# A change to a kernel

A Trainium2 kernel in Tile for eight cores. Each change is traced through the code before it is run; then its result is given, and at the end why.

## The inputs

From the reference program:

~~~python
D_MODEL = 2048
BATCH = 1
SEQ = 1024
DEPTH = 1
D_MIX = D_MODEL
POOL_WIDTH = D_MIX // 2
N_POOL_GROUPS = 4
POOL_GROUP_WIDTH = POOL_WIDTH // N_POOL_GROUPS
POOL_WINDOWS = (2, 4, 8, 16)
ATTN_WIDTH = D_MIX - POOL_WIDTH
HEAD_DIM = 128
N_HEADS = ATTN_WIDTH // HEAD_DIM
N_KV_HEADS = 2
HEAD_GROUP = N_HEADS // N_KV_HEADS
IDX_HEADS = 16
IDX_DIM = 64
TOPK_MAX = 256
ATTN_BLOCK = 128
N_BUCKETS = 32
MAX_DISTANCE = 128
N_GROUPS = 4
EXPERTS_PER_GROUP = 8
N_EXPERTS = N_GROUPS * EXPERTS_PER_GROUP
TOPK_EXPERTS = 2
D_EXPERT = D_MODEL // 4
MOE_BLOCK = 128
EPS = 1e-6
NEG_INF = -1e30
P_IN = (POOL_WIDTH + N_HEADS * HEAD_DIM + 2 * N_KV_HEADS * HEAD_DIM
        + IDX_HEADS * IDX_DIM + IDX_DIM + IDX_HEADS)
kernel_name = "hybrid_pool_dsa_hmoe_block"
_drawn_inputs = setup_float32
def setup_float32(seed: int = 0) -> dict:
    key = jax.random.key(0)
    ks = jax.random.split(key, 20)
    f32 = jnp.float32
    nrm = lambda k, shape, sc: jax.random.normal(k, shape, f32) * sc
    return {
        "x": nrm(ks[0], (BATCH, SEQ, D_MODEL), 1.0),
        "c": nrm(ks[1], (BATCH, D_MODEL), 1.0),
        "w_ada": nrm(ks[2], (DEPTH, D_MODEL, 6 * D_MODEL), 0.5 * D_MODEL ** -0.5),
        "b_ada": nrm(ks[3], (DEPTH, 6 * D_MODEL), 0.02),
        "g_mix": 1.0 + nrm(ks[4], (DEPTH, D_MODEL), 0.05),
        "w_in": nrm(ks[5], (DEPTH, D_MODEL, P_IN), D_MODEL ** -0.5),
        "w_pool": nrm(ks[6], (DEPTH, N_POOL_GROUPS, POOL_GROUP_WIDTH, POOL_GROUP_WIDTH), POOL_GROUP_WIDTH ** -0.5),
        "pool_scale": 1.0 + nrm(ks[7], (DEPTH, POOL_WIDTH), 0.1),
        "rel_bias": nrm(ks[8], (N_BUCKETS, N_HEADS), 0.5),
        "w_out": nrm(ks[9], (DEPTH, D_MIX, D_MODEL), D_MIX ** -0.5),
        "g_ffn": 1.0 + nrm(ks[10], (DEPTH, D_MODEL), 0.05),
        "w_group": nrm(ks[11], (DEPTH, D_MODEL, N_GROUPS), D_MODEL ** -0.5),
        "b_group": nrm(ks[12], (DEPTH, N_GROUPS), 0.01),
        "w_router": nrm(ks[13], (DEPTH, D_MODEL, N_EXPERTS), D_MODEL ** -0.5),
        "b_router": nrm(ks[14], (DEPTH, N_EXPERTS), 0.01),
        "w_gate": nrm(ks[15], (DEPTH, N_EXPERTS, D_MODEL, D_EXPERT), D_MODEL ** -0.5),
        "w_up": nrm(ks[16], (DEPTH, N_EXPERTS, D_MODEL, D_EXPERT), D_MODEL ** -0.5),
        "w_down": nrm(ks[17], (DEPTH, N_EXPERTS, D_EXPERT, D_MODEL), D_EXPERT ** -0.5),
        "g_final": 1.0 + nrm(ks[18], (D_MODEL,), 0.05),
    }
def setup_float32(seed=0):
    import zlib
    import numpy as np
    out = dict(_drawn_inputs(seed))
    spreads = {}
    factors = {'g_mix': 3.957, 'rel_bias': 4.409, 'g_ffn': 3.101, 'b_group': 8.0, 'b_router': 8.0}
    for name, (base, spread) in spreads.items():
        noise = np.random.default_rng([zlib.crc32(name.encode()), seed]).standard_normal(out[name].shape)
        drawn = base * np.exp(spread * noise) if base else spread * noise
        out[name] = __import__('jax').numpy.asarray(drawn.astype(out[name].dtype))
    for name, factor in factors.items():
        out[name] = (out[name] * factor).astype(out[name].dtype)
    return out
def setup_inputs():
    return {k: jnp.asarray(v).astype(jnp.bfloat16) for k, v in setup_float32(0).items()}
~~~

## The kernel

This version passes the check below. Parts that the changes do not touch are left out, as marked.

~~~python
import math
from contextlib import ExitStack
import numpy as np
import ml_dtypes
import concourse.bass as bass
from concourse import mybir
from concourse.kernels.custom_comms.mesh import (
    tile_mesh_allgather_device,
    tile_mesh_alltoall_device,
)
BF = mybir.dt.bfloat16
F32 = mybir.dt.float32
F16 = mybir.dt.float16
U32 = mybir.dt.uint32
I32 = mybir.dt.int32
ALU = mybir.AluOpType
ACT = mybir.ActivationFunctionType
X = mybir.AxisListType.X
bf16 = ml_dtypes.bfloat16
RG = [list(range(8))]
CORES = ("core_a", "core_b", "hbm")
EPS = 1e-6
NEG = -1e30
TOPK = 256
N_BISECT = 14
DBG = None
def input_shard_spec():
    return {
        "x": (None, CORES, None),
        "c": (None, CORES),
        "w_ada": (None, CORES, None),
        "w_gate": (None, CORES, None, None),
        "w_up": (None, CORES, None, None),
        "w_down": (None, CORES, None, None),
    }
def _bucket_onehot():
    d = np.maximum(1023 - np.arange(2048), 0)
    rf = np.maximum(d, 1).astype(np.float32)
    large = 16 + (np.log(rf / np.float32(16)) / np.float32(math.log(8.0)) * np.float32(16)).astype(np.int32)
    large = np.minimum(large, 31)
    b = np.where(d < 16, d, large)
    return (np.arange(32)[:, None] == b[None, :]).astype(bf16)
def _pool_tables():
    tab = np.zeros((8, 128, 4, 3, 128), np.float32)
    t = np.arange(128)
    for pid in range(8):
        for g, w in enumerate((2, 4, 8, 16)):
            cnt = np.minimum(128 * pid + t + 1, w).astype(np.float32)
            inv = (np.float32(1) / cnt).astype(np.float32)
            win = (t[:, None] <= t[None, :]) & (t[:, None] > t[None, :] - w)
            W = (win * inv[None, :] - np.eye(128, dtype=np.float32))[::-1]
            Wh = W.astype(bf16).astype(np.float32)
            tab[pid, :, g, 0] = Wh
            tab[pid, :, g, 1] = W - Wh
            if pid > 0:
                rel = -1 - np.arange(16)
                P = (rel[:, None] > t[None, :] - w) * inv[None, :]
                tab[pid, 16 * (pid - 1):16 * pid, g, 2] = P
    return tab.reshape(8, 128, 4 * 3 * 128).astype(bf16)
def kernel(tc, ins, outs):
    with tc.manual_schedule(engines={mybir.EngineType.PE, mybir.EngineType.SP}):
        emit(tc, ins, outs)
def emit(tc, ins, outs):
    nc = tc.nc
    V, S, PE, G, SP = nc.vector, nc.scalar, nc.tensor, nc.gpsimd, nc.sync
# ... lines 66 to 78 left out
    d_pid = nc.inline_tensor(pidt, name="k_pid")
    pid = nc.partition_id()
    def dbg(name, ap):
        if DBG is None:
            return
        t = nc.dram_tensor("dbg_" + name, list(ap.shape), ap.dtype)
        G.dma_start(out=t[:], in_=ap)
    def after(inst, *deps):
        for d in deps:
            tc.add_manual_dep(inst.ins, d.ins.name, mybir.DependencyInfo(
                mybir.DependencyClass.Sync, mybir.DependencyReason.DATA), reason="issue order")
        return inst
    with tc.sbuf_pool(name="w", bufs=5) as wp, tc.sbuf_pool(name="p", bufs=1) as pool, ExitStack() as late, \
            tc.psum_pool(name="ps", bufs=2) as psb, tc.psum_pool(name="ps2", bufs=4) as pss, \
            tc.tile_pool(name="dr", bufs=1, space=bass.MemoryType.DRAM) as dr:
        def T(shape, dt, name, bufs=1, tag=None):
            return pool.tile(shape, dt, name=name, tag=tag or name, bufs=bufs)
# ... lines 96 to 99 left out
        def A1(shape, dt, name, bufs=1, tag=None):
            return pool1.tile(shape, dt, name=name, tag=tag or name, bufs=bufs)
        def A(shape, dt, name, bufs=1, tag=None):
            return cur[0].tile(shape, dt, name=name, tag=tag or name, bufs=bufs)
        def f4k(shape, dt, name):
            return A1(shape, dt, name, bufs=4, tag="f4k")
        def W(name, second=False):
            return wpools[1 if second else 0].tile([128, 8192], BF, name=name, tag="w")
        def PB(name, shape=(128, 1024), dt=F32):
            return psb.tile(list(shape), dt, name=name, tag="big")
        def PS(name, shape=(128, 512), dt=F32):
            return pss.tile(list(shape), dt, name=name, tag="sm")
        stream = []
        def bulk(out, in_, *deps):
            d = SP.dma_start(out=out, in_=in_)
            if len(stream) >= 2:
                after(d, stream[-2])
            after(d, *deps)
            stream.append(d)
            return d
        def bulk2(out, in_, n, *deps, first=()):
            h = n // 4
            for i in range(4):
                bulk(out[:, i * h:(i + 1) * h], in_[:, i * h:(i + 1) * h], *(first if i == 0 else deps if i == 3 else ()))
        cT = T([128, 2], BF, "cT")
        S.dma_start(out=cT[:], in_=ins["c"][0].rearrange("(k p) -> p k", p=128), allow_slow_non_contiguous=True)
        xb = T([128, 2048], BF, "xb")
        xb_dma = SP.dma_start(out=xb[:], in_=ins["x"][0])
        pidc = T([128, 288], F32, "pidc")
        S.dma_start(out=pidc[:], in_=d_pid[bass.ds(pid, 1)].rearrange("o p f -> (o p) f"))
        identf, antif = pidc[:, 32:160], pidc[:, 160:288]
        bias_rows = T([128, 128], BF, "bias_rows")
        G.dma_start(out=bias_rows[0:96, :], in_=ins["b_ada"][0].rearrange("(r f) -> r f", f=128))
        G.dma_start(out=bias_rows[96:112, :], in_=ins["g_mix"][0].rearrange("(r f) -> r f", f=128))
        G.dma_start(out=bias_rows[112:128, :], in_=ins["g_ffn"][0].rearrange("(r f) -> r f", f=128))
        cb = T([128, 512], BF, "cb")
        S.dma_start(out=cb[:], in_=d_cbf[:])
        ident, J, triu_t, ones_t = (cb[:, i * 128:(i + 1) * 128] for i in range(4))
        wa = {}
        def load_ada(s, *deps):
            t = W(f"wada{s}")
            wv = t[:].rearrange("p (h k n) -> p h k n", h=2, k=2)
            src = ins["w_ada"][0].rearrange("(k p) n -> p k n", p=128)
            for h in range(4):
                c0 = s * 4096 + h * 1024
                bulk(wv[:, h // 2, :, (h % 2) * 1024:(h % 2 + 1) * 1024], src[:, :, c0:c0 + 1024], *(deps if h == 2 else ()))
            wa[s] = wv
        load_ada(0, xb_dma)
        def win_chunk(name, c0, n, *deps):
            t = W(name)
            v = t[:, 0:16 * n].rearrange("p (k n) -> p k n", k=16)
            bulk2(v, ins["w_in"][0].rearrange("(k p) n -> p k n", p=128)[:, :, c0:c0 + n], 16, *deps)
            return v
        cf = T([128, 2], F32, "cf")
        V.tensor_copy(out=cf[:], in_=cT[:])
        ce = T([128, 2], F32, "ce")
        V.tensor_scalar(out=ce[:], in0=cf[:], scalar1=-1.0, scalar2=80.0, op0=ALU.mult, op1=ALU.min)
        S.activation(out=ce[:], in_=ce[:], func=ACT.Exp)
        V.tensor_scalar(out=ce[:], in0=ce[:], scalar1=1.0, scalar2=None, op0=ALU.add)
        V.reciprocal(out=ce[:], in_=ce[:])
        sil = T([128, 2], F32, "sil")
        V.tensor_tensor(out=sil[:], in0=cf[:], in1=ce[:], op=ALU.mult)
        silb = T([128, 2, 2], BF, "silb")
        V.tensor_copy(out=silb[:, :, 0], in_=sil[:])
        V.tensor_tensor(out=silb[:, :, 1], in0=sil[:], in1=silb[:, :, 0], op=ALU.subtract)
        modT = T([128, 96], F32, "modT")
        def mod_section(slot0, nslots, mid=None):
            n = nslots * 32
            src = T([128, n], F32, f"mod_src{slot0}")
            for s in range(slot0, slot0 + nslots):
                ps = PB(f"ps_mod{s}", (128, 64))
                for ct in range(32):
                    for k in range(2):
                        PE.matmul(ps[:, 2 * ct:2 * ct + 2],
                                  lhsT=wa[s][:, ct // 16, k, (ct % 16) * 128:(ct % 16 + 1) * 128],
                                  rhs=silb[:, k, :], start=(k == 0), stop=(k == 1))
                last = V.tensor_reduce(out=src[:, (s - slot0) * 32:(s - slot0 + 1) * 32],
                                       in_=ps[:].rearrange("p (c two) -> p c two", two=2), axis=X, op=ALU.add)
                yield
            allp = A1([128, 8, n], F32, f"mod_all{slot0}", tag="mod_all")
            c0 = slot0 * 32
            tile_mesh_allgather_device(tc, allp[:], src[:], "R p f -> S p R f", replica_groups=RG, stream="mod")
            if mid is not None:
                mid()
            yield last
            V.tensor_reduce(out=modT[:, c0:c0 + n], in_=allp[:].rearrange("p r c -> p c r"), axis=X, op=ALU.add)
            V.tensor_tensor(out=modT[:, c0:c0 + n], in0=modT[:, c0:c0 + n], in1=bT[:, c0:c0 + n], op=ALU.add)
        def bias_columns():
            psT = PS("ps_bias", (128, 128), BF)
            PE.transpose(psT[:], bias_rows[:], ident)
            V.tensor_copy(out=bT[:], in_=psT[:])
        bT = T([128, 128], F32, "bT")
        def rsqrt(ss, name, steps=3):
            v = T([128, 1], F32, f"v_{name}")
            y = T([128, 1], F32, f"r_{name}")
            t = T([128, 1], F32, f"t_{name}")
            V.tensor_scalar(out=v[:], in0=ss, scalar1=1.0 / 2048, scalar2=EPS, op0=ALU.mult, op1=ALU.add)
            V.tensor_scalar(out=t[:].bitcast(I32), in0=v[:].bitcast(I32), scalar1=1, scalar2=None,
                            op0=ALU.logical_shift_right)
            V.tensor_scalar(out=y[:].bitcast(I32), in0=t[:].bitcast(I32), scalar1=-1.0, scalar2=float(0x5f3759df),
                            op0=ALU.mult, op1=ALU.add)
            V.tensor_scalar(out=v[:], in0=v[:], scalar1=-0.5, scalar2=None, op0=ALU.mult)
            for _ in range(steps):
                V.tensor_scalar(out=t[:], in0=y[:], scalar1=y[:], scalar2=v[:], op0=ALU.mult, op1=ALU.mult)
                V.scalar_tensor_tensor(out=y[:], in0=t[:], scalar=1.5, in1=y[:], op0=ALU.add, op1=ALU.mult)
            return y
        def warm(n):
            ps = PB("ps_warm", (128, 512))
            for i in range(n):
                PE.matmul(ps[:], lhsT=cb[:, 0:128], rhs=cb[:], start=(i == 0), stop=(i == n - 1))
        m0 = mod_section(0, 1, bias_columns)
        next(m0)
        mod0 = next(m0)
        xn_t = W("xn")
        xn = xn_t[:].bitcast(F32)[:, 0:2048]
        ss1 = T([128, 1], F32, "ss1")
        S.activation(out=xn, in_=xb[:], func=ACT.Square, accum_out=ss1[:])
        r1 = rsqrt(ss1[:], "1")
        for i in range(2):
            V.tensor_scalar(out=xn[:, i * 1024:(i + 1) * 1024], in0=xb[:, i * 1024:(i + 1) * 1024], scalar1=r1[:],
                            scalar2=None, op0=ALU.mult)
        hhi = A1([128, 16, 128], BF, "hhi")
        hlo = A1([128, 16, 128], BF, "hlo")
        xts = []
        for q in range(0, 16, 4):
            ps = PS(f"ps_h{q}")
            for j in range(4):
                PE.transpose(ps[:, j * 128:(j + 1) * 128], xn[:, (q + j) * 128:(q + j + 1) * 128], antif)
            xts.append(ps)
        warm(9)
        next(m0, None)
        sh1 = modT[:, 0:16]
        a1 = T([128, 16], F32, "a1")
        V.scalar_tensor_tensor(out=a1[:], in0=modT[:, 16:32], scalar=1.0, in1=bT[:, 96:112], op0=ALU.add, op1=ALU.mult)
        for q in range(0, 16, 4):
# ... lines 235 to 244 left out
            G.tensor_tensor(out=hlo[:, q:q + 4, :].rearrange("p a b -> p (a b)"), in0=hf, in1=hv, op=ALU.subtract)
        def proj_steps(ps, wv, n, act_t, cut=16, cs=slice(None)):
            order = [(t, k) for ks in (range(cut), range(cut, 16)) for t in act_t for k in ks]
            for i, (t, k) in enumerate(order):
                PE.matmul(ps[:, 0:n], lhsT=t[:, k, :], rhs=wv[:, k, cs], start=(i == 0), stop=(i == 31))
                yield
        def proj(wv, n, psname, act_t=(hhi, hlo)):
            ps = PS(psname)
            for _ in proj_steps(ps, wv, n, act_t):
                pass
            return ps
        d_win = ins["w_in"][0].rearrange("(k p) n -> p k n", p=128)
        wB_t = A1([128, 16, 80], BF, "winB", tag="oh")
        bulk(wB_t[:], d_win[:, :, 3584:3664])
# ... lines 259 to 265 left out
        for q in range(4):
            t = W(f"wout{q}")
            wv = t[:].rearrange("p (k n) -> p k n", k=16)
            bulk2(wv, ins["w_out"][0].rearrange("(k p) n -> p k n", p=128)[:, :, q * 512:(q + 1) * 512], 16)
            wouts.append(wv)
        zer = T([128, 512], BF, "zer")
        G.memset(zer[:], 0.0)
        d_T = []
        def zero_table(*deps):
            t = dr.tile([1152, 512], BF, name=f"d_T{len(d_T)}")
            bulk(t[:].rearrange("(a p) f -> p a f", p=128), zer[:].unsqueeze(1).to_broadcast([128, 9, 512]), *deps)
            d_T.append(t)
        for q in range(3):
            zero_table()
        psC0 = PS("psC0")
        c0_steps = proj_steps(psC0, wC[0], 512, (hhi, hlo))
        for _ in range(16):
# ... lines 283 to 286 left out
        S.copy(out=kif[:, 64:144], in_=psB[:, 0:80])
        wi = kif[:, 128:144]
        for _ in range(8):
# ... lines 290 to 293 left out
        S.copy(out=payi[:, 0:128], in_=psKi[:])
        V.tensor_tensor(out=payi[:, 128:256], in0=psKi[:], in1=payi[:, 0:128], op=ALU.subtract)
        kvi = A1([128, 8, 256], BF, "kvi", tag="kvi")
        tile_mesh_allgather_device(tc, kvi[:], payi[:], "R p f -> S p R f", replica_groups=RG, stream="kvi")
        for _ in c0_steps:
            pass
        oh = A1([32, 1152], BF, "oh", tag="oh")
        after(G.dma_start(out=oh[:], in_=d_oh[:, bass.ds(896 - 128 * pid, 1152)]), kif_i)
        relb = T([32, 8], BF, "relb")
        after(G.dma_start(out=relb[:], in_=ins["rel_bias"][:]), kif_i)
        poolw = A1([128, 4, 3, 128], BF, "poolw")
        after(G.dma_start(out=poolw[:].rearrange("p a b c -> p (a b c)"),
                          in_=d_pool[bass.ds(pid, 1)].rearrange("o p f -> (o p) f")), kif_i)
        wpool = A1([128, 4, 2, 256], BF, "wpool")
        after(G.dma_start(out=wpool[:], in_=ins["w_pool"][0].rearrange("g (k p) d -> p g k d", p=128)), kif_i)
        psc_r = T([8, 128], BF, "psc_r")
        after(G.dma_start(out=psc_r[:], in_=ins["pool_scale"][0].rearrange("(r f) -> r f", f=128)), kif_i)
        wr = T([128, 16, 36], BF, "wr")
        after(G.dma_start(out=wr[:, :, 0:4], in_=ins["w_group"][0].rearrange("(k p) n -> p k n", p=128),
                          allow_slow_non_contiguous=True), kif_i)
        after(G.dma_start(out=wr[:, :, 4:36], in_=ins["w_router"][0].rearrange("(k p) n -> p k n", p=128),
                          allow_slow_non_contiguous=True), kif_i)
        rbb = T([128, 36], BF, "rbb")
        after(G.dma_start(out=rbb[:, 0:4], in_=ins["b_group"][0:1, :].to_broadcast([128, 4])), kif_i)
        after(G.dma_start(out=rbb[:, 4:36], in_=ins["b_router"][0:1, :].to_broadcast([128, 32])), kif_i)
        qin = f4k([128, 16, 2, 64], BF, "qin")
        qiT = A1([128, 16, 128], BF, "qiT")
        def qi_evac(ps, half):
            pv = ps[:].rearrange("p (h d) -> p h d", h=8)
            S.copy(out=qin[:, half * 8:half * 8 + 8, 0, :], in_=pv)
            V.tensor_tensor(out=qin[:, half * 8:half * 8 + 8, 1, :], in0=pv,
                            in1=qin[:, half * 8:half * 8 + 8, 0, :], op=ALU.subtract)
        def qi_transposes(half):
            q = half * 8
            ps = PS(f"psqi{q}", (128, 1024), BF)
            for j in range(8):
                PE.transpose(ps[:, j * 128:(j + 1) * 128], qin[:, q + j].rearrange("p a b -> p (a b)"), ident)
            S.copy(out=qiT[:, q:q + 8, :].rearrange("p a b -> p (a b)"), in_=ps[:])
# ... lines 332 to 334 left out
        S.activation(out=awi[:], in_=wi, func=ACT.Abs)
        S.activation(out=swi[:], in_=wi, func=ACT.Sign)
# ... lines 337 to 342 left out
        def lo_of(dst, ps, hv, name):
            t = A1([128, 512], F32, name, tag="uf", bufs=2)
            S.copy(out=t[:], in_=ps)
            G.tensor_tensor(out=dst, in0=t[:], in1=hv, op=ALU.subtract)
# ... lines 347 to 401 left out
        d_g = dr.tile([8, 1152], BF, name="d_g")
        d_halo_s = dr.tile([16, 2048], BF, name="d_halo_s")
        d_halo = dr.tile([128, 2048], BF, name="d_halo")
        a2 = T([128, 16], F32, "a2")
        sh2 = modT[:, 48:64]
        d_gt = dr.tile([1, 2048], F32, name="d_gt")
# ... lines 408 to 410 left out
        def late_mod():
            V.scalar_tensor_tensor(out=a2[:], in0=modT[:, 64:80], scalar=1.0, in1=bT[:, 112:128], op0=ALU.add, op1=ALU.mult)
            psg = PS("ps_gt", (16, 128))
            PE.transpose(psg[:], modT[:, 32:48], identf)
            gtr = T([16, 128], F32, "gtr")
            V.tensor_copy(out=gtr[:], in_=psg[:])
            G.dma_start(out=d_gt[0].rearrange("(r f) -> r f", f=128), in_=gtr[:])
            wrf = f4k([128, 16, 36], F32, "wrf")
            V.tensor_tensor(out=wrf[:], in0=wr[:], in1=a2[:].unsqueeze(2).to_broadcast([128, 16, 36]), op=ALU.mult)
            S.copy(out=wrs[:, 0], in_=wrf[:])
            V.tensor_tensor(out=wrs[:, 1], in0=wrf[:], in1=wrs[:, 0], op=ALU.subtract)
            V.tensor_copy(out=g2b[:, 0], in_=modT[:, 80:96])
            V.tensor_tensor(out=g2b[:, 1], in0=modT[:, 80:96], in1=g2b[:, 0], op=ALU.subtract)
            shb = T([128, 2, 16], BF, "shb")
            V.tensor_copy(out=shb[:, 0], in_=sh2)
            V.tensor_tensor(out=shb[:, 1], in0=sh2, in1=shb[:, 0], op=ALU.subtract)
            psc_l = PS("ps_lgc", (128, 36))
            for i in range(2):
                for k in range(16):
                    PE.matmul(psc_l[:], lhsT=shb[:, i, k:k + 1].to_broadcast([128, 128]), rhs=wr[:, k, :],
                              start=(i == 0 and k == 0), stop=(i == 1 and k == 15))
            V.tensor_tensor(out=lgc[:], in0=psc_l[:], in1=rbb[:], op=ALU.add)
        def load_bias(h):
            t = A([128, 1024], BF, f"bnat{h}", tag="bnat", bufs=2)
            base = d_g[h:h + 1, 0:1]
            G.dma_start(out=t[:], in_=bass.AP(base.tensor, base.offset, [[1, 128], [1, 1024]]))
            return t
        m1 = mod_section(1, 2)
        filler = work()
        def fill(n):
            for _ in range(n):
                if next(filler, 0) == 0:
                    return False
            return True
        psC1 = PS("psC1")
        c1_steps = proj_steps(psC1, wC[1], 512, (hhi, hlo))
        for n, _ in enumerate(c1_steps):
# ... lines 448 to 471 left out
        M = A([128, 1024], BF, "M")
# ... lines 473 to 522 left out
        for _ in tk_steps:
# ... lines 524 to 530 left out
        V.tensor_copy(out=psc[:], in_=psP[:])
# ... lines 532 to 575 left out
        G.tensor_copy(out=ident16[:], in_=identf)
        def att_scores(h):
            g = h // 4
            bnat = load_bias(h)
            bm = A([128, 1024], BF, f"bm{h}", tag="bm", bufs=2)
            (V if h < 2 else G).tensor_tensor(out=bm[:], in0=bnat[:], in1=M[:], op=ALU.add)
            ps = PB(f"ps_s{h}")
            kh, kl = [], []
            for b in range(2):
                kh.append(kvt[:, 4 * b:4 * b + 4, g * 256:g * 256 + 128])
                kl.append(kvt[:, 4 * b:4 * b + 4, g * 256 + 128:g * 256 + 256])
            o = [ps[:, b * 512:(b + 1) * 512] for b in range(2)]
            for b in range(2):
                PE.matmul(o[b], lhsT=qhi[:, h, :], rhs=kh[b], start=True, stop=False)
                PE.matmul(o[b], lhsT=qhi[:, h, :], rhs=kl[b], start=False, stop=False)
                PE.matmul(o[b], lhsT=qlo[:, h, :], rhs=kh[b], start=False, stop=True)
            nm = T([128, 1], F32, f"nm{h}", tag="nm", bufs=2)
            V.tensor_tensor_reduce(out=ps[:], in0=ps[:], in1=bm[:], scale=-1.0, scalar=3e38, op0=ALU.add, op1=ALU.min,
                                   accum_out=nm[:])
            P = A([128, 1024], F16, f"P{h}", tag="P", bufs=2)
            sm = T([128, 1], F32, f"sm{h}", tag="smx", bufs=2)
            S.activation(out=P[:], in_=ps[:], func=ACT.Exp, scale=-1.0, bias=nm[:], accum_out=sm[:])
            V.reciprocal(out=sm[:], in_=sm[:])
            return P, sm
        def att_pt(h, P):
            pt = PS(f"pt{h}", (128, 1024), F16)
            for j in range(8):
                PE.transpose(pt[:, j * 128:(j + 1) * 128], P[:, j * 128:(j + 1) * 128], ident16[:])
            ph = A([128, 8, 128], F16, f"ph{h}", tag="ph", bufs=2)
            phf = ph[:].rearrange("p a b -> p (a b)")
            S.copy(out=phf[:, 0:384], in_=pt[:, 0:384])
            V.tensor_copy(out=phf[:, 384:1024], in_=pt[:, 384:1024])
            return ph
        def att_pv(h, ph, sm):
            g = h // 4
            po = PS(f"po{h}", (128, 128))
            for j in range(8):
                for i in range(2):
                    PE.matmul(po[:], lhsT=ph[:, j, :], rhs=kvt[:, j, 512 + i * 256 + g * 128:640 + i * 256 + g * 128],
                              start=(j == 0 and i == 0), stop=(j == 7 and i == 1))
            V.tensor_scalar(out=of[:, h * 128:(h + 1) * 128], in0=po[:], scalar1=sm[:], scalar2=None, op0=ALU.mult)
        def o_transpose(q):
            ps = PS(f"ps_oT{q}")
            for j in range(4):
                PE.transpose(ps[:, j * 128:(j + 1) * 128], of[:, (q + j) * 128:(q + j + 1) * 128], antif)
            hv = mixh[:, 8 + q:12 + q, :].rearrange("p a b -> p (a b)")
            S.copy(out=hv, in_=ps[:])
            V.tensor_tensor(out=mixl[:, 8 + q:12 + q, :].rearrange("p a b -> p (a b)"), in0=ps[:], in1=hv,
                            op=ALU.subtract)
        Ps, phs = {0: att_scores(0), 1: att_scores(1)}, {}
        pool_windows()
        phs[0] = att_pt(0, Ps[0][0])
        Ps[2] = att_scores(2)
        att_pv(0, phs[0], Ps[0][1])
        phs[1] = att_pt(1, Ps[1][0])
        pool_project()
        next(m1, None)
        late_mod()
        ph1.close()
        wpools.append(late.enter_context(tc.sbuf_pool(name="w2", bufs=3, side="right", reuse_waits="tile")))
        def load_expert(e, *deps):
            tg, tu, td = (W(f"{n}{e}", e == 0) for n in ("wg", "wu", "wd"))
            wg = tg[:].rearrange("p (k n) -> p k n", k=16)
            wu = tu[:].rearrange("p (k n) -> p k n", k=16)
            wd = td[:].rearrange("p (k n) -> p k n", k=4)
            bulk2(wg, ins["w_gate"][0, e].rearrange("(k p) n -> p k n", p=128), 16, first=deps)
            bulk2(wu, ins["w_up"][0, e].rearrange("(k p) n -> p k n", p=128), 16)
            bulk2(wd, ins["w_down"][0, e].rearrange("(k p) n -> p k n", p=128), 4)
            return wg, wu, wd
        wexp = {0: load_expert(0)}
        for h in range(3, 8):
            Ps[h] = att_scores(h)
            att_pv(h - 2, phs[h - 2], Ps[h - 2][1])
            phs[h - 1] = att_pt(h - 1, Ps[h - 1][0])
            if h == 6:
                o_transpose(0)
        att_pv(6, phs[6], Ps[6][1])
        phs[7] = att_pt(7, Ps[7][0])
        att_pv(7, phs[7], Ps[7][1])
        dbg("of", of[:])
        ph2.close()
        cur[0] = late.enter_context(tc.sbuf_pool(name="pb", bufs=1, reuse_waits="tile"))
        gt1b = A([128, 2048], F32, "gt1b", tag="gtb")
        G.dma_start(out=gt1b[:], in_=d_gt[0:1, :].to_broadcast([128, 2048]))
        x1 = A([128, 2048], F32, "x1")
        x1b = A([128, 2048], BF, "x1b")
        ss2 = T([128, 5], F32, "ss2")
        d_xn = dr.tile([1024, 2048], BF, name="d_xn")
        wexp[1] = load_expert(1)
        nmm = [0]
        psr = PS("psr", (128, 36))
        def x1_transposes(k0, n):
            pt = PS(f"ps_x1T{k0}")
            c = slice(0, n * 128)
            for j in range(n):
                PE.transpose(pt[:, j * 128:(j + 1) * 128], x1[:, (k0 + j) * 128:(k0 + j + 1) * 128], identf)
            th = A([128, 4, 128], BF, f"th{k0}", tag="th", bufs=2)
            tl = A([128, 4, 128], BF, f"tl{k0}", tag="tl", bufs=2)
            thf = th[:].rearrange("p a b -> p (a b)")
            S.copy(out=thf[:, c], in_=pt[:, c])
            V.tensor_tensor(out=tl[:].rearrange("p a b -> p (a b)")[:, c], in0=pt[:, c], in1=thf[:, c], op=ALU.subtract)
            return th, tl
        def router_mm(k0, n, tt):
            th, tl = tt
            for l_, w_ in ((th, 0), (th, 1), (tl, 0)):
                for j in range(n):
                    PE.matmul(psr[:], lhsT=l_[:, j, :], rhs=wrs[:, w_, k0 + j, :], start=(nmm[0] == 0),
                              stop=(nmm[0] == 47))
                    nmm[0] += 1
        def residual(ps, c0, n, i):
            cs = slice(c0, c0 + n)
            V.tensor_tensor(out=x1[:, cs], in0=ps[:, 0:n], in1=gt1b[:, cs], op=ALU.mult)
            V.tensor_tensor(out=x1[:, cs], in0=x1[:, cs], in1=xb[:, cs], op=ALU.add)
            sq = A([128, 512], BF, f"sq{i}", tag="y", bufs=4)
            S.activation(out=sq[:, 0:n], in_=x1[:, cs], func=ACT.Square, accum_out=ss2[:, i:i + 1])
        pieces = [(0, 0, 512), (1, 0, 512), (2, 0, 512), (3, 0, 256), (3, 256, 256)]
        prev = None
        for i, (q, o, n) in enumerate(pieces):
            c0 = q * 512 + o
            ps = PS(f"ps_wo{i}")
            for m, _ in enumerate(proj_steps(ps, wouts[q], n, (mixh, mixl), 12 if i == 0 else 16, slice(o, o + n))):
                if i == 0 and m == 8:
                    o_transpose(4)
                if i and m == (12 if n == 512 else 14):
                    tt = x1_transposes(*prev)
                if i and m == (24 if n == 512 else 30):
                    router_mm(*prev, tt)
            residual(ps, c0, n, i)
            prev = (c0 // 128, n // 128)
            if o + n == 512:
                cs = slice(q * 512, (q + 1) * 512)
                if q < 3:
                    G.tensor_copy(out=x1b[:, cs], in_=x1[:, cs])
                else:
                    G.tensor_copy(out=x1b[:, c0 - o:c0], in_=x1[:, c0 - o:c0])
                    S.copy(out=x1b[:, c0:c0 + n], in_=x1[:, c0:c0 + n])
                tile_mesh_allgather_device(tc, d_xn[:, cs], x1b[:, cs], "R p c -> S (R p) c", replica_groups=RG,
                                           stream=f"xn{q}")
        dbg("x1", x1[:])
        router_mm(*prev, x1_transposes(*prev))
        gt2b = A([128, 2048], F32, "gt2b", tag="gtb")
        for q in range(4):
            ps = PS(f"ps_gt2{q}")
            for j in range(4):
                for i in range(2):
                    PE.matmul(ps[:, j * 128:(j + 1) * 128],
                              lhsT=g2b[:, i, 4 * q + j:4 * q + j + 1].to_broadcast([128, 128]), rhs=ident,
                              start=(i == 0), stop=(i == 1))
            S.copy(out=gt2b[:, q * 512:(q + 1) * 512], in_=ps[:])
        sst = T([128, 1], F32, "sst")
        V.tensor_reduce(out=sst[:], in_=ss2[:], axis=X, op=ALU.add)
        r2 = rsqrt(sst[:], "2", 2)
        lg = T([128, 36], F32, "lg")
        V.scalar_tensor_tensor(out=lg[:], in0=psr[:], scalar=r2[:], in1=lgc[:], op0=ALU.mult, op1=ALU.add)
        gm = T([128, 1], F32, "gm")
        V.tensor_reduce(out=gm[:], in_=lg[:, 0:4], axis=X, op=ALU.max, negate=True)
        ohn = T([128, 4], F32, "ohn")
        V.tensor_scalar(out=ohn[:], in0=lg[:, 0:4], scalar1=gm[:], scalar2=0.0, op0=ALU.add, op1=ALU.is_lt)
        elm = T([128, 4, 8], F32, "elm")
        V.scalar_tensor_tensor(out=elm[:], in0=ohn[:].unsqueeze(2).to_broadcast([128, 4, 8]), scalar=NEG,
                               in1=lg[:, 4:36].rearrange("p (g e) -> p g e", g=4), op0=ALU.mult, op1=ALU.add)
        elmf = elm[:].rearrange("p g e -> p (g e)")
        e_top = T([128, 8], F32, "e_top")
        V.max(out=e_top[:], in_=elmf)
        sel = T([128, 32], BF, "sel")
        V.tensor_scalar(out=sel[:], in0=elmf, scalar1=e_top[:, 1:2], scalar2=None, op0=ALU.is_ge)
        scan = [T([128, 12, 4], BF, f"scan{i}") for i in range(4)]
        for t in scan:
            G.memset(t[:, 0:4, :], 0.0)
        msk = scan[0][:, 4:12, :]
        tile_mesh_alltoall_device(tc, msk, sel[:].rearrange("p (a b) -> p a b", a=8), replica_groups=RG, stream="sel")
        nm1 = T([128, 1], F32, "nm1")
        nm1_i = V.tensor_scalar(out=nm1[:], in0=e_top[:, 0:1], scalar1=-1.0, scalar2=None, op0=ALU.mult)
        gex = T([128, 4], F32, "gex")
        pg = T([128, 1], F32, "pg")
        S.activation(out=gex[:], in_=lg[:, 0:4], func=ACT.Exp, bias=gm[:], accum_out=pg[:])
        ge_e = T([128, 32], F32, "ge_e")
        e2 = T([128, 1], F32, "e2")
        S.activation(out=e2[:], in_=e_top[:, 1:2], func=ACT.Exp, bias=nm1[:])
        S.activation(out=ge_e[:], in_=elmf, func=ACT.Exp, bias=nm1[:])
        V.tensor_scalar(out=e2[:], in0=e2[:], scalar1=1.0, scalar2=pg[:], op0=ALU.add, op1=ALU.mult)
        V.reciprocal(out=e2[:], in_=e2[:])
        gates = T([128, 8, 5], F32, "gates")
        V.tensor_copy(out=gates[:, :, 4:5], in_=r2[:].unsqueeze(1).to_broadcast([128, 8, 1]))
        V.scalar_tensor_tensor(out=gates[:, :, 0:4], in0=ge_e[:].rearrange("p (a b) -> p a b", a=8), scalar=e2[:],
                               in1=sel[:].rearrange("p (a b) -> p a b", a=8), op0=ALU.mult, op1=ALU.mult)
        gall5 = T([128, 8, 5], F32, "gall5")
        tile_mesh_alltoall_device(tc, gall5[:], gates[:], replica_groups=RG, stream="gates")
        gall = gall5[:, :, 0:4]
        prow = pidc[:, 1:2]
        slot_i = T([128, 128], I32, "slot_i")
        G.iota(slot_i[:], pattern=[[1, 128]], base=1, channel_multiplier=0)
        slotf = T([128, 128], BF, "slotf")
        G.tensor_copy(out=slotf[:], in_=slot_i[:])
        info = T([128, 8, 4, 6], BF, "info")
        for b in range(8):
            G.memset(info[:, b, :, 1], float(128 * b))
        G.tensor_copy(out=info[:, :, :, 0], in_=prow.unsqueeze(2).to_broadcast([128, 8, 4]))
        for i in range(3):
# ... lines 775 to 777 left out
        mskf = msk.rearrange("p a b -> p (a b)")
        PE.matmul(psd[:], lhsT=triu_t, rhs=mskf, start=True, stop=False)
        PE.matmul(psd[:], lhsT=ones_t, rhs=scan[3][:, 4:12, :].rearrange("p a b -> p (a b)"), start=False, stop=True)
        pos = T([128, 8, 4], BF, "pos")
        posf = pos[:].rearrange("p a b -> p (a b)")
        V.scalar_tensor_tensor(out=posf, in0=psd[:], scalar=1.0, in1=mskf, op0=ALU.add, op1=ALU.mult)
        G.tensor_copy(out=info[:, :, :, 2], in_=gall)
        G.tensor_tensor(out=info[:, :, :, 3], in0=gall, in1=info[:, :, :, 2], op=ALU.subtract)
        for e in range(4):
            G.tensor_copy(out=info[:, :, e, 4:5], in_=gall5[:, :, 4:5])
            G.tensor_tensor(out=info[:, :, e, 5:6], in0=gall5[:, :, 4:5], in1=info[:, :, e, 4:5], op=ALU.subtract)
        def dispatch(e, *deps):
            oneh = A([128, 8, 128], BF, f"oneh{e}", tag="oneh", bufs=2)
            after(V.tensor_tensor(out=oneh[:], in0=slotf[:].unsqueeze(1).to_broadcast([128, 8, 128]),
                                  in1=pos[:, :, e:e + 1].to_broadcast([128, 8, 128]), op=ALU.is_equal), *deps)
            ps = PS(f"ps_inf{e}", (128, 6))
            for c in (slice(0, 2), slice(2, 6)):
                for b in range(8):
                    PE.matmul(ps[:, c], lhsT=oneh[:, b, :], rhs=info[:, b, e, c], start=(b == 0), stop=(b == 7))
                if c.start == 0:
                    tokf = T([128, 1], F32, f"tokf{e}", tag="tokf", bufs=4)
                    V.tensor_reduce(out=tokf[:], in_=ps[:, 0:2], axis=X, op=ALU.add)
                    tok_u = T([128, 1], U32, f"toku{e}", tag="toku", bufs=4)
                    V.tensor_copy(out=tok_u[:], in_=tokf[:])
                    xg = A([128, 2048], BF, f"xg{e}", tag="xg", bufs=2)
                    gi = G.indirect_dma_start(out=xg[:], out_offset=None, in_=d_xn[:],
                                              in_offset=bass.IndirectOffsetOnAxis(ap=tok_u[:, 0:1], axis=0))
            inf = T([128, 2], F32, f"inf{e}", tag="inf", bufs=4)
            V.tensor_reduce(out=inf[:], in_=ps[:, 2:6].rearrange("p (a two) -> p a two", two=2), axis=X, op=ALU.add)
            gat, rst = inf[:, 0:1], inf[:, 1:2]
            emp = T([128, 1], F32, f"emp{e}", tag="emp", bufs=2)
            V.tensor_scalar(out=emp[:], in0=gat, scalar1=0.0, scalar2=None, op0=ALU.is_equal)
            dst = T([128, 1], F32, f"dst{e}", tag="dst", bufs=2)
            V.scalar_tensor_tensor(out=dst[:], in0=prow, scalar=1024.0, in1=emp[:], op0=ALU.add, op1=ALU.mult)
            dst_u = T([128, 1], U32, f"dstu{e}", tag="dstu", bufs=4)
            V.tensor_tensor(out=dst_u[:], in0=dst[:], in1=tokf[:], op=ALU.add)
            return xg, dst_u, gat, rst, gi
        def gather(e, d):
            xg, rst = d[0], d[3]
            V.tensor_scalar(out=xg[:], in0=xg[:], scalar1=rst, scalar2=None, op0=ALU.mult)
            ht = A([128, 16, 128], BF, f"ht{e}", tag="ht", bufs=2)
            for q in range(0, 16, 8):
                ps = PS(f"ps_xg{e}_{q}", (128, 1024), BF)
                for j in range(8):
                    PE.transpose(ps[:, j * 128:(j + 1) * 128], xg[:, (q + j) * 128:(q + j + 1) * 128], ident)
                for j in range(8):
                    k = q + j
                    o, i_ = ht[:, k, :], ps[:, j * 128:(j + 1) * 128]
                    if j % 2:
                        S.activation(out=o, in_=i_, func=ACT.Identity, scale=a2[:, k:k + 1], bias=sh2[:, k:k + 1])
                    else:
                        V.tensor_scalar(out=o, in0=i_, scalar1=a2[:, k:k + 1], scalar2=sh2[:, k:k + 1],
                                        op0=ALU.mult, op1=ALU.add)
            return ht
        def gate_up(e, ht, wts):
            pg_, pu = PS(f"ps_g{e}"), PS(f"ps_u{e}")
            order = [(f, k) for f in range(4) for k in range(16)]
            first = [(f, k) for k in range(16) for f in range(4)]
            for ps, w in ((pg_, wts[0]), (pu, wts[1])):
                for i, (f, k) in enumerate(first if e == 0 and ps is pg_ else order):
                    PE.matmul(ps[:, f * 128:(f + 1) * 128], lhsT=w[:, k, f * 128:(f + 1) * 128],
                              rhs=ht[:, k, :], start=(i == 0), stop=(i == 63))
            sg = A([128, 512], F32, f"sg{e}", tag="sg", bufs=1)
            S.activation(out=sg[:], in_=pg_[:], func=ACT.Silu)
            at = A([128, 4, 128], BF, f"at{e}", tag="at", bufs=2)
            V.tensor_tensor(out=at[:].rearrange("p a b -> p (a b)"), in0=pu[:], in1=sg[:], op=ALU.mult)
            return at
        def down(e, at, wd, dst_u, gat):
            for q in range(4):
                y = A([128, 512], BF, f"y{e}_{q}", tag="y", bufs=4)
                ps = PB(f"ps_y{e}_{q}", (128, 512))
                for f in range(4):
                    PE.matmul(ps[:], lhsT=at[:, f, :], rhs=wd[:, f, q * 512:(q + 1) * 512],
                              start=(f == 0), stop=(f == 3))
                V.scalar_tensor_tensor(out=y[:], in0=ps[:], scalar=gat, in1=gt2b[:, q * 512:(q + 1) * 512], op0=ALU.mult,
                                       op1=ALU.mult)
                G.indirect_dma_start(out=d_T[q][:], out_offset=bass.IndirectOffsetOnAxis(ap=dst_u[:, 0:1], axis=0),
                                     in_=y[:], in_offset=None, compute_op=ALU.add)
        disp = {0: dispatch(0)}
        hts = {0: gather(0, disp[0])}
        disp[1] = dispatch(1, disp[0][4])
        zero_table(disp[0][4])
        wexp[2] = load_expert(2)
        wexp[3] = load_expert(3)
        for e in range(4):
            at = gate_up(e, hts[e], wexp[e])
            if e + 1 < 4:
                hts[e + 1] = gather(e + 1, disp[e + 1])
            if e + 2 < 4:
                disp[e + 2] = dispatch(e + 2)
            down(e, at, wexp[e][2], disp[e][1], disp[e][2])
        x2 = x1
        ss3 = T([128, 4], F32, "ss3")
        gfb = A([128, 2048], BF, "gfb", tag="xg", bufs=2)
        G.dma_start(out=gfb[:], in_=ins["g_final"][:].unsqueeze(0).to_broadcast([128, 2048]))
        for q in range(4):
            if q % 2 == 0:
                t = W(f"recv{q}")
            rv = t[:, (q % 2) * 4096:(q % 2 + 1) * 4096].rearrange("p (r f) -> p r f", r=8)
            cs = slice(q * 512, (q + 1) * 512)
            tile_mesh_alltoall_device(tc, rv, d_T[q][0:1024, :], "R (S t) d -> S t R d", replica_groups=RG, stream=f"c{q}")
            ps = PS(f"ps_c{q}")
            for b in range(8):
                PE.matmul(ps[:], lhsT=ident, rhs=rv[:, b, :], start=(b == 0), stop=(b == 7))
            V.tensor_tensor(out=x2[:, cs], in0=ps[:], in1=x1[:, cs], op=ALU.add)
            sq = A([128, 512], BF, f"sq3{q}", tag="y", bufs=4)
            S.activation(out=sq[:], in_=x2[:, cs], func=ACT.Square, accum_out=ss3[:, q:q + 1])
        sst3 = T([128, 1], F32, "sst3")
        V.tensor_reduce(out=sst3[:], in_=ss3[:], axis=X, op=ALU.add)
        r3 = rsqrt(sst3[:], "3", 2)
        fin = x1b
        for q in range(4):
            cs = slice(q * 512, (q + 1) * 512)
            if q % 2 == 0:
                t = W(f"og{q}")
            V.scalar_tensor_tensor(out=fin[:, cs], in0=x2[:, cs], scalar=r3[:], in1=gfb[:, cs], op0=ALU.mult,
                                   op1=ALU.mult)
            tv = t[:, (q % 2) * 4096:(q % 2 + 1) * 4096].rearrange("p (r f) -> p r f", r=8)
            tile_mesh_allgather_device(tc, tv, fin[:, cs], "R p f -> S p R f", replica_groups=RG, stream=f"o{q}")
            SP.dma_start(out=outs[0][0].rearrange("(r p) f -> p r f", p=128)[:, :, cs], in_=tv)
~~~

## The check

Each version is built for the chip and then run in the instruction-level simulator with its race detector on. The run must end, and the outputs must be finite and agree with the reference within bounds. A version can fail by a data race, a semaphore race, a deadlock, NaN or inf, wrong values, a read of memory that it has not written, or a refusal by the build. The simulator fills memory that was never written with NaN and refuses most reads of bytes that still belong to an earlier tile. Tile gives a tile its slot at its first write; tiles of one tag take their slots in the order in which the code first writes them, while other ready work may be reordered; a deadlock over slots is found when the kernel is built.

## Change 1, to the kernel above

~~~diff
--- before.py
+++ after.py
@@ -4,6 +4,11 @@
 import ml_dtypes
 import concourse.bass as bass
 from concourse import mybir
+from concourse.libnrt import (
+    PhysicalAddress,
+    get_dma_mask_from_physical,
+    logical_to_physical_core_id,
+)
 from concourse.kernels.custom_comms.mesh import (
     tile_mesh_allgather_device,
     tile_mesh_alltoall_device,
@@ -189,19 +194,13 @@
             PE.transpose(psT[:], bias_rows[:], ident)
             V.tensor_copy(out=bT[:], in_=psT[:])
         bT = T([128, 128], F32, "bT")
-        def rsqrt(ss, name, steps=3):
+        mhalf = T([128, 1], F32, "mhalf")
+        G.memset(mhalf[:], -0.5)
+        def rsqrt(ss, name):
             v = T([128, 1], F32, f"v_{name}")
             y = T([128, 1], F32, f"r_{name}")
-            t = T([128, 1], F32, f"t_{name}")
-            V.tensor_scalar(out=v[:], in0=ss, scalar1=1.0 / 2048, scalar2=EPS, op0=ALU.mult, op1=ALU.add)
-            V.tensor_scalar(out=t[:].bitcast(I32), in0=v[:].bitcast(I32), scalar1=1, scalar2=None,
-                            op0=ALU.logical_shift_right)
-            V.tensor_scalar(out=y[:].bitcast(I32), in0=t[:].bitcast(I32), scalar1=-1.0, scalar2=float(0x5f3759df),
-                            op0=ALU.mult, op1=ALU.add)
-            V.tensor_scalar(out=v[:], in0=v[:], scalar1=-0.5, scalar2=None, op0=ALU.mult)
-            for _ in range(steps):
-                V.tensor_scalar(out=t[:], in0=y[:], scalar1=y[:], scalar2=v[:], op0=ALU.mult, op1=ALU.mult)
-                V.scalar_tensor_tensor(out=y[:], in0=t[:], scalar=1.5, in1=y[:], op0=ALU.add, op1=ALU.mult)
+            G.tensor_scalar(out=v[:], in0=ss, scalar1=1.0 / 2048, scalar2=EPS, op0=ALU.mult, op1=ALU.add)
+            G.tensor_tensor(out=y[:], in0=v[:], in1=mhalf[:], op=ALU.pow)
             return y
         def warm(n):
             ps = PB("ps_warm", (128, 512))
@@ -633,16 +632,15 @@
         late_mod()
         ph1.close()
         wpools.append(late.enter_context(tc.sbuf_pool(name="w2", bufs=3, side="right", reuse_waits="tile")))
-        def load_expert(e, *deps):
-            tg, tu, td = (W(f"{n}{e}", e == 0) for n in ("wg", "wu", "wd"))
-            wg = tg[:].rearrange("p (k n) -> p k n", k=16)
-            wu = tu[:].rearrange("p (k n) -> p k n", k=16)
-            wd = td[:].rearrange("p (k n) -> p k n", k=4)
-            bulk2(wg, ins["w_gate"][0, e].rearrange("(k p) n -> p k n", p=128), 16, first=deps)
-            bulk2(wu, ins["w_up"][0, e].rearrange("(k p) n -> p k n", p=128), 16)
-            bulk2(wd, ins["w_down"][0, e].rearrange("(k p) n -> p k n", p=128), 4)
-            return wg, wu, wd
-        wexp = {0: load_expert(0)}
+        wx = {}
+        def load_w(name, e, second, *deps):
+            t = W(f"{name}{e}", second)
+            n = 4 if name == "w_down" else 16
+            v = t[:].rearrange("p (k n) -> p k n", k=n)
+            bulk2(v, ins[name][0, e].rearrange("(k p) n -> p k n", p=128), n, first=deps)
+            wx[name, e] = v
+        for name in ("w_gate", "w_up", "w_down"):
+            load_w(name, 0, True)
         for h in range(3, 8):
             Ps[h] = att_scores(h)
             att_pv(h - 2, phs[h - 2], Ps[h - 2][1])
@@ -661,7 +659,9 @@
         x1b = A([128, 2048], BF, "x1b")
         ss2 = T([128, 5], F32, "ss2")
         d_xn = dr.tile([1024, 2048], BF, name="d_xn")
-        wexp[1] = load_expert(1)
+        load_w("w_gate", 1, False)
+        load_w("w_up", 1, False)
+        load_w("w_gate", 2, False)
         nmm = [0]
         psr = PS("psr", (128, 36))
         def x1_transposes(k0, n):
@@ -724,7 +724,7 @@
             S.copy(out=gt2b[:, q * 512:(q + 1) * 512], in_=ps[:])
         sst = T([128, 1], F32, "sst")
         V.tensor_reduce(out=sst[:], in_=ss2[:], axis=X, op=ALU.add)
-        r2 = rsqrt(sst[:], "2", 2)
+        r2 = rsqrt(sst[:], "2")
         lg = T([128, 36], F32, "lg")
         V.scalar_tensor_tensor(out=lg[:], in0=psr[:], scalar=r2[:], in1=lgc[:], op0=ALU.mult, op1=ALU.add)
         gm = T([128, 1], F32, "gm")
@@ -829,69 +829,92 @@
                         V.tensor_scalar(out=o, in0=i_, scalar1=a2[:, k:k + 1], scalar2=sh2[:, k:k + 1],
                                         op0=ALU.mult, op1=ALU.add)
             return ht
-        def gate_up(e, ht, wts):
+        def gate_up(e, ht):
             pg_, pu = PS(f"ps_g{e}"), PS(f"ps_u{e}")
             order = [(f, k) for f in range(4) for k in range(16)]
             first = [(f, k) for k in range(16) for f in range(4)]
-            for ps, w in ((pg_, wts[0]), (pu, wts[1])):
+            for ps, w in ((pg_, wx["w_gate", e]), (pu, wx["w_up", e])):
                 for i, (f, k) in enumerate(first if e == 0 and ps is pg_ else order):
                     PE.matmul(ps[:, f * 128:(f + 1) * 128], lhsT=w[:, k, f * 128:(f + 1) * 128],
                               rhs=ht[:, k, :], start=(i == 0), stop=(i == 63))
             sg = A([128, 512], F32, f"sg{e}", tag="sg", bufs=1)
             S.activation(out=sg[:], in_=pg_[:], func=ACT.Silu)
-            at = A([128, 4, 128], BF, f"at{e}", tag="at", bufs=2)
+            at = A([128, 4, 128], BF, f"at{e}", tag="at", bufs=3)
             V.tensor_tensor(out=at[:].rearrange("p a b -> p (a b)"), in0=pu[:], in1=sg[:], op=ALU.mult)
             return at
-        def down(e, at, wd, dst_u, gat):
-            for q in range(4):
-                y = A([128, 512], BF, f"y{e}_{q}", tag="y", bufs=4)
-                ps = PB(f"ps_y{e}_{q}", (128, 512))
-                for f in range(4):
-                    PE.matmul(ps[:], lhsT=at[:, f, :], rhs=wd[:, f, q * 512:(q + 1) * 512],
-                              start=(f == 0), stop=(f == 3))
-                V.scalar_tensor_tensor(out=y[:], in0=ps[:], scalar=gat, in1=gt2b[:, q * 512:(q + 1) * 512], op0=ALU.mult,
-                                       op1=ALU.mult)
-                G.indirect_dma_start(out=d_T[q][:], out_offset=bass.IndirectOffsetOnAxis(ap=dst_u[:, 0:1], axis=0),
-                                     in_=y[:], in_offset=None, compute_op=ALU.add)
+        def down(e, q):
+            wd, (_, dst_u, gat, _, _) = wx["w_down", e], disp[e]
+            y = A([128, 512], BF, f"y{e}_{q}", tag="y", bufs=4)
+            ps = PB(f"ps_y{e}_{q}", (128, 512))
+            for f in range(4):
+                PE.matmul(ps[:], lhsT=ats[e][:, f, :], rhs=wd[:, f, q * 512:(q + 1) * 512], start=(f == 0), stop=(f == 3))
+            V.scalar_tensor_tensor(out=y[:], in0=ps[:], scalar=gat, in1=gt2b[:, q * 512:(q + 1) * 512], op0=ALU.mult,
+                                   op1=ALU.mult)
+            G.indirect_dma_start(out=d_T[q][:], out_offset=bass.IndirectOffsetOnAxis(ap=dst_u[:, 0:1], axis=0),
+                                 in_=y[:], in_offset=None, compute_op=ALU.add)
         disp = {0: dispatch(0)}
         hts = {0: gather(0, disp[0])}
         disp[1] = dispatch(1, disp[0][4])
         zero_table(disp[0][4])
-        wexp[2] = load_expert(2)
-        wexp[3] = load_expert(3)
+        for name, x, second in (("w_up", 2, False), ("w_down", 1, False), ("w_gate", 3, True), ("w_up", 3, True),
+                                ("w_down", 2, False), ("w_down", 3, False)):
+            load_w(name, x, second)
+        ats = {}
         for e in range(4):
-            at = gate_up(e, hts[e], wexp[e])
+            ats[e] = gate_up(e, hts[e])
             if e + 1 < 4:
                 hts[e + 1] = gather(e + 1, disp[e + 1])
             if e + 2 < 4:
                 disp[e + 2] = dispatch(e + 2)
-            down(e, at, wexp[e][2], disp[e][1], disp[e][2])
+            if e == 0:
+                for q in range(4):
+                    down(0, q)
         x2 = x1
         ss3 = T([128, 4], F32, "ss3")
         gfb = A([128, 2048], BF, "gfb", tag="xg", bufs=2)
         G.dma_start(out=gfb[:], in_=ins["g_final"][:].unsqueeze(0).to_broadcast([128, 2048]))
+        rvs = []
         for q in range(4):
+            for e in range(1, 4):
+                down(e, q)
             if q % 2 == 0:
                 t = W(f"recv{q}")
             rv = t[:, (q % 2) * 4096:(q % 2 + 1) * 4096].rearrange("p (r f) -> p r f", r=8)
+            tile_mesh_alltoall_device(tc, rv, d_T[q][0:1024, :], "R (S t) d -> S t R d", replica_groups=RG, stream=f"c{q}")
+            rvs.append(rv)
+        for q in range(4):
             cs = slice(q * 512, (q + 1) * 512)
-            tile_mesh_alltoall_device(tc, rv, d_T[q][0:1024, :], "R (S t) d -> S t R d", replica_groups=RG, stream=f"c{q}")
             ps = PS(f"ps_c{q}")
             for b in range(8):
-                PE.matmul(ps[:], lhsT=ident, rhs=rv[:, b, :], start=(b == 0), stop=(b == 7))
+                PE.matmul(ps[:], lhsT=ident, rhs=rvs[q][:, b, :], start=(b == 0), stop=(b == 7))
             V.tensor_tensor(out=x2[:, cs], in0=ps[:], in1=x1[:, cs], op=ALU.add)
             sq = A([128, 512], BF, f"sq3{q}", tag="y", bufs=4)
             S.activation(out=sq[:], in_=x2[:, cs], func=ACT.Square, accum_out=ss3[:, q:q + 1])
         sst3 = T([128, 1], F32, "sst3")
         V.tensor_reduce(out=sst3[:], in_=ss3[:], axis=X, op=ALU.add)
-        r3 = rsqrt(sst3[:], "3", 2)
+        r3 = rsqrt(sst3[:], "3")
         fin = x1b
+        every = []
+        for q in range(4):
+            if q % 2 == 0:
+                t = W(f"og{q}")
+            every.append(t[:, (q % 2) * 4096:(q % 2 + 1) * 4096].rearrange("p (r f) -> p r f", r=8))
         for q in range(4):
             cs = slice(q * 512, (q + 1) * 512)
-            if q % 2 == 0:
-                t = W(f"og{q}")
-            V.scalar_tensor_tensor(out=fin[:, cs], in0=x2[:, cs], scalar=r3[:], in1=gfb[:, cs], op0=ALU.mult,
-                                   op1=ALU.mult)
-            tv = t[:, (q % 2) * 4096:(q % 2 + 1) * 4096].rearrange("p (r f) -> p r f", r=8)
-            tile_mesh_allgather_device(tc, tv, fin[:, cs], "R p f -> S p R f", replica_groups=RG, stream=f"o{q}")
-            SP.dma_start(out=outs[0][0].rearrange("(r p) f -> p r f", p=128)[:, :, cs], in_=tv)
+            V.scalar_tensor_tensor(out=fin[:, cs], in0=x2[:, cs], scalar=r3[:], in1=gfb[:, cs], op0=ALU.mult, op1=ALU.mult)
+        with tc.collective(replica_groups=RG, shared_outs=every, sems=4, stream="out") as cc:
+            for arm in tc.SwitchCoreId([mybir.EngineType.Pool, mybir.EngineType.SP]):
+                rank = arm.logical % 8
+                phys = [logical_to_physical_core_id(arm.logical - rank + r, arm.node_id_4, trn_type="TRN2") for r in range(8)]
+                to = PhysicalAddress.from_phys(phys[0])
+                for q in range(4):
+                    cc.remote_dma(every[q][:, rank, :], fin[:, q * 512:(q + 1) * 512], remote_sem=cc.sems[q],
+                                  pid=to.pnc, routing_id=to.rid,
+                                  dma_engine_mask=get_dma_mask_from_physical(phys[rank], phys[0]))
+                if rank == 0:
+                    inc = sum(get_dma_mask_from_physical(p, phys[0]).bit_count() for p in phys)
+                    for q in range(4):
+                        cc.wait_inc(cc.sems[q], inc, acquire=[every[q]])
+                    for q in range(4):
+                        SP.dma_start(out=outs[0][0].rearrange("(r p) f -> p r f", p=128)[:, :, q * 512:(q + 1) * 512],
+                                     in_=every[q])
~~~

### Trace

1. Hunks in order.
 - Imports: `PhysicalAddress`, `get_dma_mask_from_physical`, `logical_to_physical_core_id`.
 - `rsqrt`: the DVE bit trick and Newton steps become `G.tensor_scalar` plus `G.tensor_tensor(... op=ALU.pow)` with a new `mhalf` [128,1]; the `steps` argument and the `t_` tiles go.
 - `load_expert` becomes `load_w(name, e, second)`, filling `wx`; expert 0 stays in pool `w2`.
 - Before the out projection: `w_gate1`, `w_up1`, `w_gate2` instead of all of expert 1.
 - `r2` and `r3` calls lose the step count.
 - `gate_up` reads `wx`; tag `at` goes from 2 to 3 slots; `down(e, q)` handles one quarter; six loads follow, two of them in `w2`.
 - The downs of experts 1 to 3 move into the all-to-all loop; the sums move to a second loop.
 - The four final all-gathers become one `tc.collective` that sends every core's rows to rank 0, and only rank 0 writes `outs`.

2. `rsqrt` operands. `ss` is SBUF fp32 (`ss1`, `sst`, `sst3`), and `v`, `y`, `mhalf` are SBUF [128,1]. GpSimd cannot touch PSUM, and nothing here is in PSUM. `mhalf` is written by `G.memset(mhalf[:], -0.5)` before the first call. The value is (ss/2048 + 1e-6)^-0.5 with a positive base, so it is finite. Each Pool instruction reads the partitions that the same Q7 core wrote, so the cross-core warning of the Trainium skill's GPSIMD page does not bite, and Tile adds its semaphores anyway. Whether GpSimd takes `pow` in a tensor_tensor the Trainium skill does not say; no printed line contradicts it.

3. Names. Are old call forms left? `rsqrt(ss1[:], "1")` fits the new signature, and the two calls with `2` are edited. Every printed `wexp` use is replaced. `down` unpacks `(_, dst_u, gat, _, _)` and `dispatch` returns `xg, dst_u, gat, rst, gi`: five items, in the right positions. `ats = {}` is bound before the first `down`. The loop variable `x` does not hide the axis constant `X`. Settled.

4. Slots of pool `w`, 5 slots. At the first new load, `wout0..3` hold four. `w_gate1` takes the fifth, `w_up1` waits for a wout to be released by the out projection, and `w_gate2` for another. The old code wrote three tiles at this place too. After the dispatch, `w_up2` and `w_down1` take the last two wout slots. The holders are then g1, u1, g2, u2, d1.
 `w_down2` needs one of those five: `w_gate1`, after gate_up(1). `w_down3` needs `w_up1`, also after gate_up(1).

5. Pool `w2`, 3 slots: g0, u0, d0. `w_gate3` and `w_up3` need two releases: g0 and u0 after gate_up(0), or d0 after the four `down(0, q)`. Can SP, in program order, block something PE needs first? SP order: zero_table, u2, d1, g3, u3, d2, d3. PE order: gate_up(0), gather 1, dispatch 2, down(0), gate_up(1), gather 2, dispatch 3, gate_up(2), gather 3, gate_up(3), downs.
 - g3 and u3 block until gate_up(0), which needs g0, u0 and `hts[0]`: g0 and u0 are earlier than g3 on SP, and `hts[0]` waits for nothing behind g3.
 - down(0) needs d0 and `d_T[3]`: zero_table precedes.
 - d2 and d3 block until gate_up(1), which needs g1 and u1: loaded earlier.
 - gate_up(2) needs g2 and u2; both precede g3.
 - gate_up(3) needs g3 and u3, before d2.
 - the downs of 2 and 3 need d2 and d3, which wait only for gate_up(1).
 No cycle appears.

6. Late tiles of `w`. The holders are g2, u2, d1, d2, d3. `recv0` first written by the all-to-all of q=0 may take g2 after gate_up(2), and `recv2` u2. `og0` and `og2` then take two of d1, d2, d3, released after `down(e, 3)`, or recv slots after the sums. Nothing those releases need waits for `og`.

7. Tag `at`, 3 slots of 1024 bytes. at0 dies in down(0), at e == 0; at1, at2, at3 live until the end. at3 takes at0's slot, so no stall arises, whereas 2 slots would have hung: at3's write would wait for at1, whose last reader follows. The third slot is necessary and present. It adds 1 KiB in pool `pb`; the total cannot be formed with lines left out.

8. Values that live longer. `gat` sits in tag `inf` with bufs=4, `dst_u` in `toku`-like tag `dstu` with bufs=4: one per expert, no reuse. `emp`, `dst` with 2 are consumed within dispatch. `xg` with 2: xg2 after gather(0), xg3 after gather(1), `gfb` after gather(2); all these readers come earlier. `ht` with 2: ht3 is written after gate_up(1) has read ht1. Tag `y` with 4: `y1_0`, `y2_0`, `y3_0`, `y1_1` rotate, each freed by its own scatter; the `sq3` tiles come last in code order too, since the sums are in the second loop.

9. Accumulating scatters. For one q, `down(1,q)`, `down(2,q)`, `down(3,q)` now follow each other closely into the same `d_T[q]`. The Trainium skill's DMA page warns that an accumulate beside another write of the same bytes is lost without a semaphore wait. `d_T[q]` is a `dr.tile`, and both calls name `out=d_T[q][:]` whole, so Tile records a write-after-write and waits. The all-to-all then reads `d_T[q][0:1024, :]`, a tracked read after these writes.

10. PSUM. `ps_y` uses tag `big`, 2 slots of two banks: each is evacuated by the DVE before reuse. `ps_c{q}` uses `sm`; at the end `pg_`, `pu` are released. The `start` and `stop` flags are unchanged: f from 0 to 3, b from 0 to 7.

11. `rvs`. rv0 and rv1 are halves of `recv0`, rv2 and rv3 of `recv2`. The sum of q reads `rvs[q]`, written by collective c{q}. Both tiles stay live together: two slots, available by step 6.

12. Final collective. Each core sends `fin[:, q*512:(q+1)*512]`, [128,512], to `every[q][:, rank, :]`, [128,512] on rank 0. For rank 0, 3 and 7 the rows are disjoint, so nothing overlaps. Each q has its own `cc.sems[q]`, so no increment of another q can meet a wait. `inc` sums the mask bit counts over all eight sources, including rank 0 itself, using the same mask function with the same arguments as the senders. So the wait passes only with all eight pieces landed, if one increment comes per engine; the Trainium skill describes each participating engine posting +1.

13. May a peer write rank 0's `og` slot while `w_down` data is still read there? `shared_outs=every` declares those tiles to the collective, which is where the ready handshake with peers belongs; its body is not printed. Rank 0 reads `every[q]` after `cc.wait_inc(..., acquire=[every[q]])`. Other ranks never read it.

14. Output. `r p f` with p=128 puts rank r's rows at 128r, as before. Ranks 1 to 7 no longer write `outs`. Would the check read them? The printed check does not say per core; the gather onto rank 0 is consistent with one core's result being read. This remains the main doubt.

15. Left out: mod_section, pool_project, pool_windows, top_k, work in part; none of the changed lines lies there. Slot orders, tuple positions, accumulate order and semaphore counts close. The riskiest new access is the remote write into `every[q]`, closed by `shared_outs=every` and by the `cc.wait_inc` on a per-q semaphore. The forecast is a pass, with the rank 0 output and the `pow` on GpSimd as remaining risks.

Verdict before the run: it passes the check (chance of passing: 68 in 100).

### Result

The version passed the check.

## Why change 1 passed

A near version read memory that it had not written, or went out of bounds:

~~~text
concourse.bass_interp.WorkerFailure: Worker process crashed during simulation: 2 (exit code 1), 3 (exit code 1), 4 (exit code 1), 5 (exit code 1), 6 (exit code 1), 7 (exit code 1)
Worker 2 raised RuntimeError: Attempt to read data for sbuf tensor og0_3283 (id: 299) accessed memory that's potentially conflicting with
- w_down1_2297 (line 112, id: 240)
(The other workers' errors are in this exception's `raised`, and on stderr.)
~~~

From that version to this one:

~~~diff
--- before.py
+++ after.py
@@ -904,5 +904,5 @@
             V.scalar_tensor_tensor(out=fin[:, cs], in0=x2[:, cs], scalar=r3[:], in1=gfb[:, cs], op0=ALU.mult, op1=ALU.mult)
         with tc.collective(replica_groups=RG, shared_outs=every, sems=4, stream="out") as cc:
-            for arm in tc.SwitchCoreId([mybir.EngineType.Pool]):
+            for arm in tc.SwitchCoreId([mybir.EngineType.Pool, mybir.EngineType.SP]):
                 rank = arm.logical % 8
                 phys = [logical_to_physical_core_id(arm.logical - rank + r, arm.node_id_4, trn_type="TRN2") for r in range(8)]
@@ -916,4 +916,5 @@
                     for q in range(4):
                         cc.wait_inc(cc.sems[q], inc, acquire=[every[q]])
-        for q in range(4):
-            SP.dma_start(out=outs[0][0].rearrange("(r p) f -> p r f", p=128)[:, :, q * 512:(q + 1) * 512], in_=every[q])
+                    for q in range(4):
+                        SP.dma_start(out=outs[0][0].rearrange("(r p) f -> p r f", p=128)[:, :, q * 512:(q + 1) * 512],
+                                     in_=every[q])
~~~

The collective sends only to `phys[0]`: `cc.remote_dma(every[q][:, rank, :], fin[...], ...)` targets one core, so `every[q]` is filled on rank 0 alone. On ranks 1 to 7 nothing writes the `og` tiles. In the old code each core could store its own copy, because `tile_mesh_allgather_device` filled `tv` on every core.

What keeps this version right is that the `SP.dma_start` stands under `if rank == 0:`, in an arm of `tc.SwitchCoreId([mybir.EngineType.Pool, mybir.EngineType.SP])`, with SP now among the engines that take the arms. In the near version the store follows the switch and runs on all ranks. Worker 2 stops there, and workers 3 to 7 crash too, with errors that are not printed: on worker 2 `og0` conflicts with `w_down1`, the earlier holder of that slot, whose bytes were never replaced on those cores. Worker 1 is not in the list.

On rank 0 `cc.wait_inc` by itself holds no engine and only declares the count; `acquire=[every[q]]` makes the later SP read wait for the count. The rule that a read of bytes still belonging to an earlier tile is refused comes from the check, and the message shows it. Behaviour on a chip is not run.

The trace in hindsight. The forecast was right. Step 13 decided it, with "Other ranks never read it", but it gave this in one clause. The trace did not name the SP entry in `SwitchCoreId` or the placing of the store inside the arm as what makes it true, and step 15 credited `shared_outs` and the semaphore instead. One remark is false: step 15 counts `mod_section` among the parts left out, but it is printed whole, and nothing rests on that. Step 7's recount holds: with two `at` slots, `down(3, 0)` would need at3 before `down(1, 3)` frees at1. The result settles two doubts for this check: `pow` on GpSimd is accepted, and output from rank 0 alone suffices. Step 13's handshake was a guess from an unprinted body. Step 4's start, four `wout` tiles and one more slot, leans partly on left-out lines.

To carry over. When an all-gather is replaced by a send to one core, check that every later read of the receive tile runs on that core only, inside an arm that also covers the reading engine, and waits through `acquire=`.
